# A change to a kernel

A Trainium2 kernel in raw Bass. Each change is traced through the code before it is run; then its result is given, and at the end why.

## The inputs

From the reference program:

~~~python
D_MODEL = 1024
BATCH = 1
SEQ = 512
DEPTH = 2
EPS = 1e-6
N_BRANCHES = 3
POOL_WINDOWS = (2, 4, 8, 16)
POOL_GROUP = 128
POOL_WIDTH = POOL_GROUP * len(POOL_WINDOWS)
SSM_GROUP = 16
SSM_GROUPS = 32
SSM_WIDTH = SSM_GROUP * SSM_GROUPS
SSM_STATE = 64
HEAD_DIM = 64
HEADS_PER_GROUP = 4
ATTN_PATTERNS = ((128, 1), (512, 4), (2048, 16))
ATTN_HEADS = HEADS_PER_GROUP * len(ATTN_PATTERNS)
ATTN_WIDTH = ATTN_HEADS * HEAD_DIM
ATTN_OUT = HEADS_PER_GROUP * HEAD_DIM
ATTN_BLOCK = 128
ROPE_THETA = 10000.0
IN_SPLITS = (POOL_WIDTH, SSM_WIDTH, ATTN_WIDTH, ATTN_WIDTH, ATTN_WIDTH, N_BRANCHES * D_MODEL)
IN_COLS = sum(IN_SPLITS)
PEER_HEADS = 8
PEER_NKEYS = 128
PEER_EXPERTS = PEER_NKEYS * PEER_NKEYS
PEER_QDIM = 256
PEER_TOPK = 16
PEER_CHUNK = 128
kernel_name = "hybrid_pool_s5_dilated_attn_peer"
F32 = jnp.float32
~~~

The reference program's inputs, by name, type and shape:

~~~text
x: float32 [1, 512, 1024]
positions: int32 [1, 512]
norm1_g: float32 [2, 1024]
w_in: float32 [2, 1024, 6400]
pool_w: float32 [2, 4, 128, 128]
pool_scale: float32 [2, 512]
pool_proj: float32 [2, 512, 1024]
ssm_a_re: float32 [2, 32, 64]
ssm_a_im: float32 [2, 32, 64]
ssm_log_dt: float32 [2, 32]
ssm_b_re: float32 [2, 32, 64, 16]
ssm_b_im: float32 [2, 32, 64, 16]
ssm_c_re: float32 [2, 32, 16, 64]
ssm_c_im: float32 [2, 32, 16, 64]
ssm_d: float32 [2, 512]
ssm_glu: float32 [2, 512, 1024]
ssm_proj: float32 [2, 512, 1024]
attn_proj: float32 [2, 256, 1024]
w_out: float32 [2, 1024, 1024]
norm2_g: float32 [2, 1024]
peer_wq: float32 [2, 1024, 2048]
peer_k1: float32 [2, 128, 128]
peer_k2: float32 [2, 128, 128]
peer_u: float32 [2, 16384, 1024]
peer_v: float32 [2, 16384, 1024]
final_g: float32 [1024]
~~~

## The kernel

This version passes the check below. Parts that the changes do not touch are left out, as marked.

~~~python
import math
from collections import deque
from contextlib import ExitStack
import numpy as np
import concourse.bass as bass
from concourse import mybir
F32 = mybir.dt.float32
I32 = mybir.dt.int32
U32 = mybir.dt.uint32
ALU = mybir.AluOpType
ACT = mybir.ActivationFunctionType
AX = mybir.AxisListType
P = 128
L = 512
D = 1024
DEPTH = 2
KD = D // P
NT = L // P
EPS = 1e-6
N = 256
STAGES = 2 * DEPTH
CH = N // 4
POOL_WINDOWS = (2, 4, 8, 16)
PAIRS = 16
HEAD = 64
SLOTS = 4
SCALE = HEAD ** -0.5
NEG = -1e30
LOWEST = -3.0e38
HIST = 16
BLK = 8 * P
RING = 6
PH = 8
TOPK = 16
NKEYS = 128
EXPERTS = NKEYS * NKEYS
PICKS = PH * TOPK
TILES = DEPTH * NT
NU = 6
NV = 6
GROUP = 8
LAG = 12
V_AHEAD = 4
DIAGS = 4
V_G1, V_G2, V_PSCALE, V_D4, V_ARE, V_AIM, V_END = 0, 8, 16, 20, 36, 52, 68
TWO_PI_HI = 6.28125
TWO_PI_MID = 0.0019350051879882812
TWO_PI_LO = 2 * math.pi - TWO_PI_HI - TWO_PI_MID
ROUND = 1.5 * 2.0 ** 23
PI_SAFE = 3.1415925
# ... lines 51 to 53 left out
    def __init__(self, eng, sem):
        self.eng, self.sem, self.n = eng, sem, 0
    def step(self, ins):
        ins.then_inc(self.sem, 1)
        self.n += 1
    def settle(self):
        if self.n:
            self.eng.wait_ge(self.sem, self.n)
    def link(self, ins):
        self.step(ins)
        self.settle()
# ... lines 65 to 81 left out
def attention_order(u, att, fill):
    out = []
    for n, (T, h) in enumerate(att):
        out += [("att_s", u, T, h, g) for g in range(3)] + [("att_e", u, T, h)]
        if n:
            out.append(("att_o", u) + att[n - 1])
        out += fill[n]
        out += [("att_p", u, T, h, part) for part in range(att_parts(T))]
    return out + [("att_o", u) + att[-1]]
def merge_order(u, later=()):
    out = []
    for mm in range(4):
        for b in range(3):
            out += [("branch", u, mm, b), ("gate", u, mm, b)]
    return out + [("out", u, i) for i in range(4)] + list(later) + [("mean", u, 1)]
def query_order(u):
    out = [("htok", u, 0, 0), ("htok", u, 0, 1)]
    for h in range(PH):
        out += [("wq", u, h), ("score", u, h), ("top", 2 * u, h), ("settle", 2 * u, h)]
    for h in range(PH):
        out += [("top", 2 * u + 1, h), ("settle", 2 * u + 1, h)]
    return out + [("htok", u, 1, 0), ("htok", u, 1, 1)]
def stage_order(u):
    out = [("squares", u, 0), ("mean", u, 0), ("ssm_u", u, 0), ("ssm_u", u, 1)]
    out += [("inject", u)] if u % 2 else []
    out += [(kind, u, i) for kind in ("q", "k", "v") for i in range(3)]
    att = [(2 * (u % 2) + T, h) for T in range(2) for h in range(SLOTS)]
    fill = [[("ssm_x", u, 0), ("ssm_x", u, 1)], [("ssm_y", u, 0)], [("ssm_x", u, 2), ("ssm_x", u, 3)], [("ssm_y", u, 1)],
            [("pool_u", u, 0), ("pool_u", u, 1), ("windows", u)], [("glu_gate", u, 0), ("glu_val", u, 0)],
            [("glu_gate", u, 1), ("glu_val", u, 1)], [("mix", u, 0), ("mix", u, 1)]]
    return out + attention_order(u, att, fill) + merge_order(u) + query_order(u)
def att_parts(T):
    return -(-att_blocks(T) // 4)
def att_blocks(T):
    return 2 * (T + 1) + (2 if T else 1)
def att_columns(T):
    w, near = (T + 1) * P, (2 if T else 1) * P
    return ((w, near), (0, w), (w + near, w))
CHAIN = {
# ... lines 121 to 125 left out
    "settle": ("DVE", "ACT"), "angles": ("DVE", "ACT"), "masks": ("PE", "DVE"), "pa": ("DVE", "ACT"), "pb": ("DVE",), "pd": ("DVE",), "ptb": ("DVE",), "pca": ("DVE",),
    "ptab": ("DVE",), "tb": ("PE", "ACT"), "wt": ("PE", "ACT", "DVE"), "drain": ("DVE", "PE", "DVE"), "store": ("DVE",),
}
RINGED = ("mean", "ssm_u", "ssm_x", "ssm_y", "q", "k", "v", "att_s", "att_p", "att_o", "pool_u", "mix", "glu_gate", "glu_val",
          "branch", "gate", "out", "wq", "score", "htok", "tb", "wt")
def weight_of(item, part):
    kind, eng = item[0], CHAIN[item[0]][part]
    if eng == "PE":
        T = item[2] if kind in ("att_s", "att_p", "att_o") else 0
        return {"mean": (8, .45), "ssm_x": (8, .2), "ssm_y": (24, .2), "att_s": (2, .5), "att_p": (4, .25),
                "att_o": (att_blocks(T), .25), "mix": (2, .45), "glu_gate": (8, .45), "glu_val": (8, .45),
                "branch": (8 if item[-1] < 2 else 4, .45) if kind == "branch" else 0, "score": (4, .25), "htok": (4, .2),
                "tb": (4, .2), "wt": (16, .25), "masks": (2, .2), "drain": (8, .2)}.get(kind, (16, .45))
    if eng == "ACT":
        return {"squares": (4, .6), "mean": (1, .5), "ssm_u": (16, .29), "ssm_y": (16, .29), "q": (4, .6), "k": (4, .6),
                "att_e": (1, 1.0), "att_o": (1, .3), "mix": (2, .4), "out": (1, .6), "pa": (2, .3), "wt": (3, .4),
                "settle": (1, .2), "angles": (2, .5)}.get(kind, (1, .65))
    return {"mean": (9, .5), "ssm_x": (22, .42), "inject": (6, .17), "q": (3, .7), "k": (3, .7), "att_s": (1, .6),
            "att_e": (2, .2), "windows": (13, .7), "glu_val": (1, .7), "gate": (2, .7), "out": (1, .7), "top": (30, .35),
            "settle": (3, .2), "angles": (12, .5), "masks": (10, .2), "pa": (45, .2), "pb": (44, .2), "pd": (8, .7), "ptb": (18, .7), "pca": (24, .7), "ptab": (75, .3),
            "wt": (4, .25), "drain": (2, .7)}.get(kind, (1, .3))
def final_part(kind):
    return len(CHAIN[kind]) - 1
def prior(item):
    kind, u = item[0], item[1]
    end = lambda *it: (it, final_part(it[0]))
    if kind == "squares":
        return [end("drain", 2 * u - 4 + i) for i in range(2)] if u >= 2 else []
    if kind == "mean":
        return [end("squares", u, 0)] if item[2] == 0 else [end("out", u, i) for i in range(4)]
    if kind == "ssm_x":
        ready = [end("ssm_u", u, item[2] // 2)] + ([end("inject", u)] if u % 2 else [])
# ... lines 158 to 162 left out
    if kind in ("ssm_u", "q", "k", "v", "pool_u"):
# ... lines 164 to 177 left out
    if kind in ("glu_gate", "glu_val"):
# ... lines 179 to 200 left out
    if kind in ("pd", "ptab"):
        return [end("pb", u)]
    if kind in ("ptb", "pca"):
# ... lines 204 to 209 left out
def freeing_part(item):
    return {"q": 2, "k": 2, "mean": 1, "gate": 2, "out": 1, "wt": 2}.get(item[0], 1)
def whole_order():
    out = first_order()
    for u in range(1, STAGES):
        out += stage_order(u)
    return out
ORDER = whole_order()
RING_UNITS = [item for item in ORDER if item[0] in RINGED]
UNIT = {item: n for n, item in enumerate(RING_UNITS)}
def bank_holder(n):
    item = RING_UNITS[n]
    if item[0] == "branch":
        return ("gate",) + item[1:], 2
    return item, freeing_part(item)
def ordinals(kinds):
    out = {}
    for item in ORDER:
        if item[0] in kinds:
            out[item] = len(out)
    return out
W_IN_MAIN = 3328
PIECE = {}
def layout():
    names = [("ssm_u", m) for m in range(4)] + [("q", m) for m in range(6)] + [("k", m) for m in range(6)]
    names += [("v", i) for i in range(6)] + [("pool_u", g) for g in range(4)] + [("mix",)]
    names += [("glu_gate", i) for i in range(2)] + [("glu_val", i) for i in range(2)]
    for mm in range(4):
        names += [("branch", mm, 0), ("branch", mm, 1), ("branch", mm, 2)]
    names += [("gate", m, b) for m in range(8) for b in range(3)]
    names += [("out", m) for m in range(8)] + [("wq", j) for j in range(16)]
    return {name: n for n, name in enumerate(names)}
LAYOUT = layout()
PIECES = len(LAYOUT)
PARS = ("tab0", "tb0", "tb1", "ca0", "ca1", "wt0", "tab1", "tb2", "tb3", "ca2", "ca3", "wt1")
def pieces_of(item):
    kind, u = item[0], item[1]
    if kind in ("ssm_u", "q", "k", "out", "pool_u"):
# ... lines 248 to 258 left out
    if kind in ("glu_gate", "glu_val"):
# ... lines 260 to 267 left out
def piece_list():
    out, at = [], {}
    for item in RING_UNITS:
        for name in pieces_of(item):
            at[(item[1], name)] = len(out)
            out.append((item[1], name, UNIT[item]))
    return out, at
PIECE_LIST, PIECE_AT = piece_list()
MIX_END = {u: UNIT[("mix", u, 1)] for u in range(STAGES)}
def ring_holders(item):
    out = []
    for name in pieces_of(item):
        c = PIECE_AT[(item[1], name)]
        if c >= RING:
            u, was, _ = PIECE_LIST[c - RING]
            if was[0] == "par" and was[1].startswith("tab"):
                out.append((("ssm_x", u, 2 * int(was[1][3]) + 1), 1))
    return out
SLOT_US = 3.3
FREE_US = 2.0
SOON = 24
def make_plan():
    slots, done = [], {}
    queue = {"ACT": deque(), "DVE": deque(), "TOP": deque(), "PREP": deque()}
    order, at, left = ORDER, 0, None
    u = v = 0
    end_of = {}
    shut = []
    def ready(keys, s):
        return all(k in done and done[k] < s for k in keys)
    def advance(item, part, s):
        done[(item, part)] = s
        chain = CHAIN[item[0]]
        if part + 1 < len(chain):
            enqueue(item, part + 1, s)
    def enqueue(item, part, s):
        eng = CHAIN[item[0]][part]
        if eng == "PE":
            shut.append((item, part, s))
            return
        if eng == "DVE" and item[0] in ("top", "settle"):
            eng = "TOP"
        elif eng == "DVE" and item[0] in ("pa", "pb", "pd", "ptb", "pca", "ptab"):
            eng = "PREP"
        queue[eng].append([item, part, weight_of(item, part)[0], s + 1])
    def read_before(item, s):
        if item[0] != "settle" or item[1] < 2:
            return True
        pick = PICKS * (item[1] - 2) + TOPK * item[2] + TOPK - 1
        return end_of.get(pick, s) + 4 < s
# ... lines 318 to 333 left out
    while at < len(order) or v < TILES * PICKS or any(queue.values()) or shut:
        slot = {"u": None, "v": None, "PE": [], "ACT": [], "DVE": []}
        chosen = (("settle", u // PICKS, u % PICKS // TOPK), 1 if u % GROUP == GROUP - 1 else 0)
        htok = (("htok", u // PICKS // 2, u // PICKS % 2, 1), 1)
        if u < TILES * PICKS and ready([chosen, htok], s):
            slot["u"] = u
        if v < u and v // GROUP * GROUP + GROUP <= u and (v // GROUP * GROUP + GROUP - 1) in end_of \
                and s - end_of[v // GROUP * GROUP + GROUP - 1] >= LAG - GROUP + 1 + v % GROUP:
            slot["v"] = v
        busy = slot["u"] is not None or slot["v"] is not None
        pe = SLOT_US - (1.75 if slot["v"] is not None else 0.05) if busy else FREE_US
        dve = max(0.45, SLOT_US - (1.45 if slot["u"] is not None else 0)) if busy else FREE_US
        act = SLOT_US - 0.6 if busy else FREE_US
        for job in list(shut):
            if job[2] < s:
                slot["PE"].append((job[0], job[1], 0))
                pe -= 1.6
                advance(job[0], job[1], s)
                shut.remove(job)
        while at < len(order) and pe > 0:
            item = order[at]
# ... lines 355 to 389 left out
                enqueue(("drain", tile), 0, s)
# ... lines 391 to 395 left out
PLAN = make_plan()
def gather_order():
    out = []
    for s, slot in enumerate(PLAN):
        if slot["u"] is not None:
            out.append((s, "u", slot["u"]))
        if slot["v"] is not None:
            out.append((s - V_AHEAD, "v", slot["v"]))
    return [(table, pick) for _, table, pick in sorted(out)]
GATHERS = gather_order()
def trunk(nc, x_cm, positions, inv_freq, weights, keys, vecs, log_dt, ssm_bc, pool_edge, table_u, table_v, final_g, out_cm):
    par = nc.dram_tensor("ssm_par", (DEPTH * len(PARS) * P, BLK), F32)
    with ExitStack() as ctx:
        def sb(name, shape, dt=F32):
            return ctx.enter_context(nc.sbuf_tensor(name, shape, dt))
        def sem(name):
            return ctx.enter_context(nc.semaphore(name))
        xT = sb("xT", [P, KD, L])
        cosT = sb("cosT", [P, L])
        sinT = sb("sinT", [P, L])
# ... lines 416 to 434 left out
        TEMP = 9536
        temp = sb("temp", [P, TEMP])
        def tcut(at, n):
            assert at + n <= TEMP, (at, n)
            return temp[:, at:at + n]
# ... lines 440 to 465 left out
        HEAP = 21440
        heap = sb("heap", [P, HEAP])
        used = [0]
        def hcut(n):
            used[0] += n
            assert used[0] <= HEAP, used[0]
            return heap[:, used[0] - n:used[0]]
        rows_u = hcut(NU * D).rearrange("p (j d) -> p j d", d=D)
        rows_v = hcut(NV * D).rearrange("p (j d) -> p j d", d=D)
# ... lines 475 to 477 left out
        tile_sum = hcut(D)
        diag = hcut(DIAGS * P).rearrange("p (j c) -> p j c", c=P)
# ... lines 480 to 498 left out
        w_st = hcut(3 * GROUP).rearrange("p (i k) -> p i k", i=3)
        prep_at = [0]
        def pcut(n):
            prep_at[0] += n
            assert prep_at[0] <= HEAP, prep_at[0]
            return heap[:, prep_at[0] - n:prep_at[0]]
# ... lines 505 to 516 left out
        ps = ctx.enter_context(nc.psum_tensor("ps", [P, 8, 512], F32))
# ... lines 518 to 577 left out
        v_landed = [sem(f"v_landed{j}") for j in range(NV)]
        v_free = [sem(f"v_free{j}") for j in range(NV)]
        dotted = sem("dotted")
        gelued = sem("gelued")
        weighed = sem("weighed")
        diag_ready = sem("diag_ready")
        sum_joined = sem("sum_joined")
        sum_turned = sem("sum_turned")
# ... lines 586 to 588 left out
        ROPED = ordinals(("q", "k"))
        MASKED = ordinals(("att_s",))
        SOFT = ordinals(("att_e",))
        TURNED = ordinals(("att_p",))
        ATT_O = ordinals(("att_o",))
        GATES = ordinals(("gate",))
        SPUN = ordinals(("ssm_x",))
        NORMS = ordinals(("mean",))
        def norm_of(u, which):
            return NORMS[("mean", u, which)] if u < STAGES else 2 * STAGES + which
        def pe_pick(v):
            return True
        def pe_count(v):
            return v
        def pe_pick_at(n):
            return n
        def wait_summed(eng, v):
            eng.wait_ge(v_free[v % NV], v // NV + 1)
        def bank(item):
            return UNIT[item] % 4
        def piece(u, name, at, n):
            return ring[:, PIECE_AT[(u, name)] % RING, at:at + n]
        def run_sp(sp):
            sp.dma_start(xT[:, :, 0:N], x_cm[:, 0, :].rearrange("p (k t) -> p k t", t=N)).then_inc(x_landed[0], 16)
            sp.dma_start(vec[:], vecs).then_inc(small_landed, 16)
# ... lines 614 to 616 left out
            for c, (u, name, n) in enumerate(PIECE_LIST):
                layer = u // 2
                if c >= RING:
                    was_u, was, unit = PIECE_LIST[c - RING]
                    if was[0] == "par" and was[1].startswith("tab"):
                        sp.wait_ge(spun, SPUN[("ssm_x", was_u, 2 * int(was[1][3]) + 1)] + 1)
                    elif was[0] == "mix":
                        sp.wait_ge(tiles_done, MIX_END[was_u] + 1)
                    else:
                        sp.wait_ge(tiles_done, unit + 1)
                if name[0] == "par":
                    k = PARS.index(name[1])
                    sp.wait_ge(par_stored[k], (32 if name[1].startswith("tab") else 16) * (layer + 1))
                    sp.dma_start(ring[:, c % RING, :], par[bass.ts(layer * len(PARS) + k, P), :]).then_inc(w_landed[c % RING], 16)
                else:
                    wide_n = 512 if name[0] == "mix" or (name[0] == "branch" and name[2] == 2) else BLK
# ... lines 633 to 636 left out
                if u % 2 == 1 and u + 1 < STAGES and name == ("wq", 15):
                    sp.wait_ge(tiles_done, UNIT[("score", u, PH - 1)] + 1)
                    sp.dma_start(keysT[:], keys[bass.ts(layer + 1, P), :]).then_inc(keys_landed, 16)
            for half in range(2):
# ... lines 641 to 648 left out
        def run_pool(pool):
# ... lines 650 to 669 left out
            def blocks(layer):
                pool.wait_ge(bc_landed, 16 * (layer + 1))
                for g in range(2):
                    part, cols = slice(64 * g, 64 * g + 64), slice(16 * g, 16 * g + 16)
                    st.step(pool.tensor_copy(b_blk[part, :, :, cols], bc_in[part, 0:2, :, :]))
                    st.step(pool.tensor_copy(c_blk[part, 0, :, cols], bc_in[part, 2, :, :]))
                    st.step(pool.tensor_scalar(c_blk[part, 1, :, cols], bc_in[part, 3, :, :], -1.0, None, ALU.mult))
                st.settle()
                pool.sem_inc(blocks_ready, 1)
# ... lines 679 to 713 left out
            for layer in range(1, DEPTH):
                pool.wait_ge(bbar_ready, layer)
                pool.dma_start(bc_in.rearrange("p s g c -> p (s g c)"), ssm_bc[bass.ts(layer, P), :]).then_inc(bc_landed, 16)
                pool.wait_ge(ca_ready, layer)
                pool.wait_ge(tiles_done, UNIT[("wt", layer - 1, 3)] + 1)
                blocks(layer)
                stores(layer)
# ... lines 721 to 723 left out
            def gather(table, rows, j, pick, landed):
                tile, k = pick // PICKS, pick % PICKS
                pool.indirect_dma_start(rows[:, j, :], None, table,
                                        bass.IndirectOffsetOnAxis(expert[:, tile % 2, k:k + 1], 0)).then_inc(landed, 16)
            for table, pick in GATHERS:
# ... lines 729 to 735 left out
                else:
                    if pick >= NV:
                        pool.wait_ge(v_free[j], pick // NV)
                    gather(table_v, rows_v, j, pick, v_landed[j])
        def run_pe(pe):
            def need(item):
                for name in pieces_of(item):
                    c = PIECE_AT[(item[1], name)]
                    pe.wait_ge(w_landed[c % RING], 16 * (c // RING + 1))
            def unit(item):
                n = UNIT[item]
                if n >= 4:
                    pe.wait_ge(bank_free[n % 4], n // 4)
                need(item)
                return n % 4
            def end(mm):
                mm.then_inc(tiles_done, 1)
            def dense(item, b, names, src, rows_n=8, width=N):
                u = item[1]
                for i, name in enumerate(names):
                    for k in range(rows_n):
                        mm = pe.matmul(ps[:, b, i * width:(i + 1) * width], piece(u, name, k * P, P), src[:, k, :],
                                       start=(k == 0), stop=(k == rows_n - 1))
                        if i == len(names) - 1 and k == rows_n - 1:
                            end(mm)
                        yield
            def emit(item, part):
                kind, u = item[0], item[1]
                if kind == "drain":
                    tile = item[1]
                    pe.wait_ge(sum_joined, 2 * (tile + 1))
                    for c in range(8):
                        mm = pe.transpose(ps[:, 4 + 2 * (tile % 2) + c // 4, (c % 4) * P:(c % 4 + 1) * P],
# ... lines 769 to 792 left out
                elif kind == "out":
                    pe.wait_ge(gate_used, GATES[("gate", u, 3, 2)] + 1)
                    yield from dense(item, b, pieces_of(item), merged)
                elif kind == "wq":
# ... lines 797 to 819 left out
                elif kind == "ssm_y":
                    i = item[2]
                    pe.wait_ge(spun, SPUN[("ssm_x", u, 2 * i + 1)] + 1)
                    for mm_ in range(2):
                        for a in range(4):
# ... lines 825 to 835 left out
                elif kind == "att_s":
                    _, _, T, h, g = item
                    m, part_ = 2 * g + h // 2, slice(HEAD * (h % 2), HEAD * (h % 2) + HEAD)
                    pe.wait_ge(roped, max(ROPED[("q", u, m // 2)], ROPED[("k", u, m // 2)]) + 1)
                    query = qT[part_, m, (T % 2) * P:(T % 2 + 1) * P]
                    first = max(T - 1, 0) * P if g == 0 else 0
# ... lines 842 to 844 left out
                elif kind == "att_p":
                    _, _, T, h, part_ = item
                    pe.wait_ge(weigh_ready, SOFT[("att_e", u, T, h)] + 1)
                    for j in range(4 * part_, min(4 * part_ + 4, att_blocks(T))):
                        mm = pe.matmul(ps[:, b, (j % 4) * P:(j % 4 + 1) * P], srow[:, j * P:(j + 1) * P], weigh_d,
# ... lines 850 to 853 left out
                elif kind == "att_o":
                    _, _, T, h = item
                    pe.wait_ge(p_copied, TURNED[("att_p", u, T, h, att_parts(T) - 1)] + 1)
                    pe.wait_ge(v_ready, 3 * (u + 1))
                    blocks = [(1, t) for t in range(T + 1)] + ([(0, T - 1)] if T else []) + [(0, T)] + [(2, t) for t in range(T + 1)]
# ... lines 859 to 943 left out
                        for s in range(2):
                            mm = pe.matmul(ps[0:32, b, a * P + 32:(a + 1) * P], tb_all[:, pair, s, 3, :],
                                           ca_all[:, pair, s, 0:3, :].rearrange("p j c -> p (j c)"), start=(s == 0), stop=(s == 1))
                            yield
                    end(mm)
                else:
                    raise ValueError(item)
            def sum_pick(v):
                tile, k = v // PICKS, v % PICKS
                pe.wait_ge(diag_ready, pe_count(v) + 1)
                pe.wait_ge(v_landed[v % NV], 16 * (v // NV + 1))
                if k == 0 and tile >= 2:
                    pe.wait_ge(x_home, 2 * (tile - 1))
                for half in range(2):
                    mm = pe.matmul(ps[:, 4 + 2 * (tile % 2) + half, :], diag[:, pe_count(v) % DIAGS, :],
                                   rows_v[:, v % NV, half * 512:(half + 1) * 512], start=(k == 0), stop=(k == PICKS - 1))
                mm.then_inc(v_free[v % NV], 1)
            live = {}
            for slot in PLAN:
                if slot["v"] is not None and pe_pick(slot["v"]):
                    sum_pick(slot["v"])
                for item, part, count in slot["PE"]:
                    work = live.setdefault(item, emit(item, part))
                    if count:
                        for _ in range(count):
                            next(work, None)
                    else:
                        for _ in work:
                            pass
# ... lines 973 to 979 left out
        def run_act(act):
            st = Steps(act, act_steps)
            def done_unit(item):
                act.wait_ge(tiles_done, UNIT[item] + 1)
                return bank(item)
            def squares(u, n):
                t0 = N * (u % 2)
                for i in range(4):
                    act.activation(hT[:, 2 * i:2 * i + 2, :], xT[:, 2 * i:2 * i + 2, t0:t0 + N], ACT.Square).then_inc(squares_done, 1)
                    yield
            def emit(item, part):
                kind, u = item[0], item[1]
                if kind == "squares":
# ... lines 993 to 996 left out
                    if u:
                        act.wait_ge(tiles_done, UNIT[("htok", u - 1, 1, 1)] + 1)
                    yield from squares(u, norm_of(u, 0))
                elif kind == "mean":
# ... lines 1001 to 1007 left out
                elif kind == "ssm_u":
                    b, i = done_unit(item), item[2]
                    if u and i == 0:
                        act.wait_ge(tiles_done, UNIT[("mix", u - 1, 1)] + 1)
                    for a in range(4):
                        for j in range(4):
# ... lines 1014 to 1020 left out
                elif kind == "ssm_y":
                    b, i = done_unit(item), item[2]
                    if u and i == 0:
                        act.wait_ge(gate_used, GATES[("gate", u - 1, 3, 2)] + 1)
                    for j in range(4):
                        for a in range(4):
# ... lines 1027 to 1116 left out
                elif kind == "wq":
                    b, h = done_unit(item), item[2]
                    n = PH * u + h
                    if h >= 2:
                        act.wait_ge(tiles_done, UNIT[("score", u, h - 2)] + 1)
                    act.copy(qh[:, h % 2, :, :].rearrange("p s t -> p (s t)"), ps[:, b, :]).then_inc(q_copied, 1)
                    act.wait_ge(q_copied, n + 1)
# ... lines 1124 to 1140 left out
                elif kind == "htok":
                    _, _, t, half = item
                    b = done_unit(item)
                    if u:
                        act.wait_ge(dotted, PICKS * (2 * u - 1 + t))
                    n = 4 * u + 2 * t + half
                    if n == 0:
# ... lines 1148 to 1152 left out
                elif kind == "settle":
                    h = item[2]
                    act.wait_ge(shifted, PH * u + h + 1)
                    gate = gates[:, u % 2, h * TOPK:(h + 1) * TOPK]
                    act.activation(gate, gate, ACT.Exp, accum_out=gate_s[:, u % 2, h:h + 1]).then_inc(exp_gate, 1)
                    yield
                elif kind == "angles":
# ... lines 1160 to 1188 left out
                        dst = wt_stage[32 * i:32 * i + 32, m // 2, 512 * (m % 2):512 * (m % 2) + 512].rearrange("p (a w) -> p a w", a=4)
                        src = ps[0:32, b, :].rearrange("p (a w) -> p a w", a=4)
                        ins = act.copy(dst[:, :, 32 * i + 32:P], src[:, :, 32:P - 32 * i])
                        if i == 2:
                            ins.then_inc(wt_copied, 1)
                        yield
                else:
                    raise ValueError(item)
            def diag_of(v):
                n, g = pe_count(v), v // GROUP
                act.wait_ge(weighed, g + 1)
                if n >= DIAGS:
                    wait_summed(act, pe_pick_at(n - DIAGS))
                act.activation(diag[:, n % DIAGS, :], ident[:], ACT.Copy,
                               scale=w_st[:, g % 3, v % GROUP:v % GROUP + 1]).then_inc(diag_ready, 1)
            live = {}
            for slot, after in zip(PLAN, PLAN[1:] + [{"v": None}]):
                g = slot["u"]
                if after["v"] is not None and pe_pick(after["v"]):
                    diag_of(after["v"])
                for item, part, count in slot["ACT"]:
                    work = live.setdefault(item, emit(item, part))
                    if count:
                        for _ in range(count):
                            next(work, None)
                    else:
                        for _ in work:
                            pass
# ... lines 1217 to 1222 left out
            for half in range(2):
                act.wait_ge(x_home, 2 * (TILES - 2 + 2 * half))
                if half == 0:
                    act.wait_ge(tiles_done, len(RING_UNITS))
                else:
                    act.wait_ge(out_stored, 16)
                for _ in squares(half, 0):
                    pass
                act.wait_ge(tiles_done, len(RING_UNITS) + half + 1)
                act.activation(rms[:], ps[:, half, 0:N], ACT.Sqrt, bias=eps[:, 0:1]).then_inc(root_done, 1)
        def run_dve(dve):
            st = Steps(dve, dve_steps)
            ts = Steps(dve, top_steps)
            def done_unit(item):
                dve.wait_ge(tiles_done, UNIT[item] + 1)
                return bank(item)
# ... lines 1239 to 1274 left out
            def tt(out, a, b, op):
                st.link(dve.tensor_tensor(out, a, b, op))
            S = lambda i: small[:, i, :]
# ... lines 1278 to 1359 left out
            def square(w_re, w_im, t0, t1):
                st.step(dve.tensor_tensor(t0, w_im, w_im, ALU.mult))
                st.link(dve.tensor_tensor(t1, w_re, w_im, ALU.mult))
                yield
                st.link(dve.tensor_tensor(w_re, w_re, w_re, ALU.mult))
                yield
                st.step(dve.tensor_tensor(w_re, w_re, t0, ALU.subtract))
                st.link(dve.tensor_tensor(w_im, t1, t1, ALU.add))
                yield
            def to_circle(w_re, w_im, t0, t1):
                st.step(dve.tensor_tensor(t0, w_re, w_re, ALU.mult))
                st.link(dve.tensor_tensor(t1, w_im, w_im, ALU.mult))
                yield
                tt(t0, t0, t1, ALU.add)
                yield
                st.link(dve.tensor_scalar(t0, t0, -0.5, 1.5, ALU.mult, ALU.add))
                yield
                st.step(dve.tensor_tensor(w_re, w_re, t0, ALU.mult))
                st.link(dve.tensor_tensor(w_im, w_im, t0, ALU.mult))
                yield
# ... lines 1380 to 1383 left out
                    dve.wait_ge(tiles_done, UNIT[("wt", layer - 1, 3)] + 1)
# ... lines 1385 to 1395 left out
            def prep_powers_in(layer):
                t = [wide[:, i, :].rearrange("p (g c) -> p g c", c=32) for i in range(2)]
                for j in (2, 1, 0):
                    yield from complex_scale(tb_all[:, :, 0, j, :], tb_all[:, :, 1, j, :], tb_all[:, :, 0, j + 1, :],
                                             tb_all[:, :, 1, j + 1, :], S(14), S(15), t[0], t[1])
                dve.sem_inc(tb_ready, 1)
            def prep_powers_out(layer):
                t = [wide[:, i, :].rearrange("p (g c) -> p g c", c=32) for i in range(2)]
                if layer:
                    for k in (3, 4, 9, 10):
                        dve.wait_ge(par_stored[k], 16 * layer)
                for j in range(4):
                    x_re, x_im = (c_blk[:, 0, :, :], c_blk[:, 1, :, :]) if j == 0 else (ca_all[:, :, 0, j - 1, :], ca_all[:, :, 1, j - 1, :])
                    yield from complex_scale(ca_all[:, :, 0, j, :], ca_all[:, :, 1, j, :], x_re, x_im, S(14), S(20), t[0], t[1])
                dve.sem_inc(ca_ready, 1)
# ... lines 1411 to 1427 left out
            def spin(item):
# ... lines 1429 to 1467 left out
                if m >= 2:
                    dve.wait_ge(tiles_done, UNIT[("ssm_y", u, m // 2 - 1)] + 1)
                if u % 2:
                    st.step(dve.tensor_copy(at[:, :, :, 0], carry[:, :, 4 * m:4 * m + 4]))
# ... lines 1472 to 1493 left out
                yield
            def inject(u):
                layer = u // 2
                p_re, p_im = poles[:, layer, 1, :], poles[:, layer, 2, :]
# ... lines 1498 to 1511 left out
            def windows(u):
# ... lines 1513 to 1515 left out
                E = HIST + N
# ... lines 1517 to 1539 left out
                        st.step(dve.tensor_tensor(head, head, edge[:, g, :], ALU.mult))
                        yield
                    st.settle()
                for g, win in enumerate(POOL_WINDOWS):
                    ins = dve.scalar_tensor_tensor(pool_in[:, g, HIST:E], of[g][:, g, HIST:E], 1.0 / win, pool_in[:, g, HIST:E],
                                                   ALU.mult, ALU.subtract)
                    if g == 3:
                        ins.then_inc(pooled, 1)
                    yield
            def angles():
                dve.wait_ge(pos_landed, 96)
                st.link(dve.tensor_copy(angle, posi))
                yield
                st.link(dve.tensor_scalar(angle, angle, freq, None, ALU.mult))
                yield
                yield from reduce_angle(angle, turns, ang_c, wrap)
                dve.sem_inc(angle_ready, 1)
            def masks():
                dve.wait_ge(modmask_done, 1)
                for i, mask in enumerate((mask4, mask16)):
                    for b in range(NT):
                        st.step(dve.tensor_scalar(mask[:, b * P:(b + 1) * P], ps[:, 4 + i, 0:P], -1.0, -NEG, ALU.add, ALU.mult))
                        yield
                st.settle()
                for i, mask in enumerate((mask4, mask16)):
                    st.step(dve.tensor_tensor(mask[:, (NT - 1) * P:], mask[:, (NT - 1) * P:], mask_near[:, P:2 * P], ALU.add))
                    yield
                st.settle()
                dve.sem_inc(masks_ready, 1)
# ... lines 1569 to 1636 left out
            def settle(tile, h):
# ... lines 1638 to 1645 left out
                if tile >= 2:
                    last = PICKS * (tile - 2) + TOPK * (h + 1) - 1
                    dve.wait_ge(v_landed[last % NV], 16 * (last // NV + 1))
                dve.tensor_scalar(expert[:, tile % 2, cols], expert_f[:, cols], float(tile // NT * EXPERTS), None,
                                  ALU.add).then_inc(picks_ready, 1)
                yield
            def scale(u, n, gain, dst):
                t0 = N * (u % 2)
                dve.wait_ge(root_done, n + 1)
                dve.reciprocal(rstd[:], rms[:]).then_inc(normed, 1)
                yield
                dve.wait_ge(normed, 9 * n + 1)
                for k in range(KD):
                    dve.scalar_tensor_tensor(dst[:, k, :], xT[:, k, t0:t0 + N], gain[:, k:k + 1], rstd[:], ALU.mult,
                                             ALU.mult).then_inc(normed, 1)
                    yield
            def emit(item, part):
# ... lines 1663 to 1672 left out
                elif kind in ("q", "k"):
# ... lines 1674 to 1677 left out
                    if kind == "q" and i == 0 and u:
                        dve.wait_ge(tiles_done, UNIT[("score", u - 1, PH - 1)] + 1)
                    two = lambda v: v.rearrange("p (m t) -> p m t", m=2)
                    over = lambda v: v[:, t0:t0 + N].unsqueeze(1).broadcast_to([P, 2, N])
# ... lines 1682 to 1690 left out
                elif kind == "att_s":
# ... lines 1692 to 1696 left out
                    if g == 0:
                        if n:
                            prev = [it for it, i in SOFT.items() if i == n - 1][0]
                            dve.wait_ge(tiles_done, UNIT[("att_p",) + prev[1:] + (att_parts(prev[2]) - 1,)] + 1)
                        st.settle()
                    first, width = att_columns(T)[g]
                    mask = (mask_near[:, 2 * P - width:], mask4[:, NT * P - width:], mask16[:, NT * P - width:])[g]
                    dve.tensor_tensor_reduce(srow[:, first:first + width], ps[:, b, 0:width], mask, 1.0, LOWEST,
                                             ALU.add, ALU.max, stats[:, n % 8, g:g + 1]).then_inc(masked, 1)
                    dve.wait_ge(masked, 4 * n + g + 1)
                    dve.sem_inc(bank_free[b], 1)
# ... lines 1708 to 1733 left out
                elif kind == "gate":
                    _, _, mm, br = item
                    n = GATES[item]
                    by = bank(("branch", u, mm, br))
                    dve.wait_ge(tiles_done, UNIT[("branch", u, mm, br)] + 1)
                    dve.wait_ge(gate_sig, n + 1)
                    to = merged[:, 2 * mm:2 * mm + 2, :].rearrange("p m t -> p (m t)")
                    if br == 0:
                        dve.tensor_tensor(to, ps[:, by, :], sig[:, n % 2, :], ALU.mult).then_inc(gate_used, 1)
                        yield
                        dve.wait_ge(gate_used, n + 1)
                        dve.sem_inc(bank_free[by], 1)
                    else:
# ... lines 1747 to 1751 left out
                        dve.wait_ge(gate_used, n)
                        dve.tensor_tensor(to, to, gated, ALU.add).then_inc(gate_used, 1)
                        yield
                        dve.wait_ge(gate_used, n + 1)
# ... lines 1756 to 1794 left out
                        yield
                    st.settle()
                    dve.sem_inc(wt_ready, 1)
                    dve.sem_inc(bank_free[b], 1)
                elif kind == "drain":
                    tile = item[1]
                    at = 4 + 2 * (tile % 2)
                    if part == 0:
                        wait_summed(dve, PICKS * (tile + 1) - 1)
                        if tile:
                            dve.wait_ge(sum_turned, tile)
                        for half in range(2):
                            dve.tensor_copy(tile_sum[:, half * 512:(half + 1) * 512], ps[:, at + half, :]).then_inc(sum_joined, 1)
                            yield
                    else:
                        dve.wait_ge(sum_turned, tile + 1)
                        t0 = (tile % NT) * P
                        for half in range(2):
                            dst = xT[:, 4 * half:4 * half + 4, t0:t0 + P]
                            dve.tensor_tensor(dst, dst, ps[:, at + half, :].rearrange("p (k c) -> p k c", k=4),
                                              ALU.add).then_inc(x_home, 1)
                            yield
                else:
                    raise ValueError(item)
            def dot(pick):
                tile, g = pick // PICKS, pick // GROUP
                if pick % PICKS == 0:
                    dve.wait_ge(h_copied, 2 * (tile + 1))
                if pick % GROUP == 0 and g >= 3:
                    dve.wait_ge(gelued, g - 2)
                dve.wait_ge(u_landed[pick % NU], 16 * (pick // NU + 1))
                row = rows_u[:, pick % NU, :]
                dve.tensor_tensor_reduce(row, row, h_tok[:, tile % 2, :], 1.0, 0.0, ALU.mult, ALU.add,
                                         act_st[:, g % 3, pick % GROUP:pick % GROUP + 1]).then_inc(dotted, 1)
            def weigh(g):
                tile, k = g * GROUP // PICKS, g * GROUP % PICKS
                h = k // TOPK
                dve.wait_ge(exp_gate, PH * tile + h + 1)
                share = gate_r[:, h:h + 1]
                if k % TOPK == 0:
                    st.link(dve.reciprocal(share, gate_s[:, tile % 2, h:h + 1]))
                dve.wait_ge(gelued, g + 1)
                dve.scalar_tensor_tensor(w_st[:, g % 3, :], gelu_st[:, g % 3, :], share, gates[:, tile % 2, k:k + GROUP], ALU.mult,
                                         ALU.mult).then_inc(weighed, 1)
            live = {}
            pending = deque()
            for n_slot, slot in enumerate(PLAN):
                if slot["u"] is not None:
                    dot(slot["u"])
                    if slot["u"] % GROUP == GROUP - 1:
                        pending.append((slot["u"] // GROUP, n_slot + 2))
                if pending and pending[0][1] <= n_slot:
                    weigh(pending.popleft()[0])
                for item, part, count in slot["DVE"]:
                    work = live.setdefault((item, part), emit(item, part))
                    if count:
                        for _ in range(count):
# ... lines 1852 to 1866 left out
            def _(sp):
                run_sp(sp)
            @block.gpsimd
            def _(pool):
                run_pool(pool)
            @block.tensor
            def _(pe):
                run_pe(pe)
            @block.scalar
            def _(act):
                run_act(act)
            @block.vector
            def _(dve):
                run_dve(dve)
def pack_weights(w_in, pool_w, pool_proj, ssm_glu, ssm_proj, attn_proj, w_out, peer_wq):
    def blocks(w, cols):
        part = w[:, cols]
        return part.reshape(-1, P, part.shape[1]).transpose(1, 0, 2).reshape(P, -1)
# ... lines 1885 to 1911 left out
def kernel(x, positions, norm1_g, w_in, pool_w, pool_scale, pool_proj, ssm_a_re, ssm_a_im, ssm_log_dt,
# ... lines 1913 to 1919 left out
    skips = lambda v: np.tile(v.reshape(DEPTH, PAIRS, 32).transpose(0, 2, 1), (1, 4, 1))
# ... lines 1921 to 1925 left out
    arrays = {
        "x_cm": a["x"][0].reshape(2, N, KD, P).transpose(3, 0, 2, 1).reshape(P, 2, KD * N),
        "positions": a["positions"].astype(np.int32).reshape(1, L),
        "inv_freq": np.tile(np.power(np.float32(10000.0), -np.arange(32, dtype=np.float32) / np.float32(32)), 4)
# ... lines 1930 to 1945 left out
    args = [nc.dram_tensor(k, v.shape, mybir.dt.from_np(v.dtype), kind="ExternalInput").ap() for k, v in arrays.items()]
    args.append(nc.dram_tensor("out_cm", (P, 2, KD * N), F32, kind="ExternalOutput").ap())
# ... lines 1948 to 1952 left out
~~~

## The check

Each version is built for the chip and then run in the instruction-level simulator with its race detector on. The run must end, and the outputs must be finite and agree with the reference within bounds. A version can fail by a data race, a semaphore race, a deadlock, NaN or inf, wrong values, a read of memory that it has not written, or a refusal by the build. The simulator fills memory that was never written with NaN and refuses most reads of bytes that still belong to an earlier tile.

## Change 1, to the kernel above

~~~diff
--- before.py
+++ after.py
@@ -132,18 +132,19 @@
     kind, eng = item[0], CHAIN[item[0]][part]
     if eng == "PE":
         T = item[2] if kind in ("att_s", "att_p", "att_o") else 0
-        return {"mean": (8, .45), "ssm_x": (8, .2), "ssm_y": (24, .2), "att_s": (2, .5), "att_p": (4, .25),
-                "att_o": (att_blocks(T), .25), "mix": (2, .45), "glu_gate": (8, .45), "glu_val": (8, .45),
-                "branch": (8 if item[-1] < 2 else 4, .45) if kind == "branch" else 0, "score": (4, .25), "htok": (4, .2),
-                "tb": (4, .2), "wt": (16, .25), "masks": (2, .2), "drain": (8, .2)}.get(kind, (16, .45))
+        return {"mean": (8, .43), "ssm_x": (8, .28), "ssm_y": (24, .28), "att_s": (1, .25 + .0017 * att_blocks(T) * 43), "att_p": (4, .28),
+                "att_o": (att_blocks(T), .28), "mix": (2, .43), "glu_gate": (8, .43), "glu_val": (8, .43),
+                "branch": (8 if item[-1] < 2 else 4, .43) if kind == "branch" else 0, "score": (4, .28), "htok": (4, .2),
+                "tb": (4, .2), "wt": (16, .28), "masks": (2, .3), "drain": (8, .2)}.get(kind, (16, .43))
     if eng == "ACT":
         return {"squares": (4, .6), "mean": (1, .5), "ssm_u": (16, .29), "ssm_y": (16, .29), "q": (4, .6), "k": (4, .6),
-                "att_e": (1, 1.0), "att_o": (1, .3), "mix": (2, .4), "out": (1, .6), "pa": (2, .3), "wt": (3, .4),
-                "settle": (1, .2), "angles": (2, .5)}.get(kind, (1, .65))
-    return {"mean": (9, .5), "ssm_x": (22, .42), "inject": (6, .17), "q": (3, .7), "k": (3, .7), "att_s": (1, .6),
-            "att_e": (2, .2), "windows": (13, .7), "glu_val": (1, .7), "gate": (2, .7), "out": (1, .7), "top": (30, .35),
-            "settle": (3, .2), "angles": (12, .5), "masks": (10, .2), "pa": (45, .2), "pb": (44, .2), "pd": (8, .7), "ptb": (18, .7), "pca": (24, .7), "ptab": (75, .3),
-            "wt": (4, .25), "drain": (2, .7)}.get(kind, (1, .3))
+                "att_e": (1, .25 + .0011 * att_blocks(item[2]) * P) if kind == "att_e" else 0, "att_o": (1, .3), "mix": (2, .4),
+                "out": (1, .6), "pa": (2, .3), "wt": (3, .4), "settle": (1, .2), "angles": (2, .5), "score": (2, .38)}.get(kind, (1, .65))
+    return {"mean": (9, .62), "ssm_x": (17, .43), "inject": (5, .2), "q": (3, .69), "k": (3, .69), "att_s": (1, .55),
+            "att_e": (2, .24), "windows": (13, .55), "glu_val": (1, .7), "gate": (2 if kind == "gate" and item[3] else 1, .7),
+            "out": (1, .7), "top": (22, .41), "settle": (3, .21), "angles": (12, .5), "masks": (10, .2), "pa": (45, .2),
+            "pb": (44, .2), "pd": (8, .6), "ptb": (18, .55), "pca": (24, .55), "ptab": (75, .3), "wt": (4, .29),
+            "drain": (2, .7)}.get(kind, (1, .3))
 def final_part(kind):
     return len(CHAIN[kind]) - 1
 def prior(item):
@@ -283,7 +284,7 @@
             if was[0] == "par" and was[1].startswith("tab"):
                 out.append((("ssm_x", u, 2 * int(was[1][3]) + 1), 1))
     return out
-SLOT_US = 3.3
+SLOT_US = 3.1
 FREE_US = 2.0
 SOON = 24
 def make_plan():
@@ -340,9 +341,10 @@
         if v < u and v // GROUP * GROUP + GROUP <= u and (v // GROUP * GROUP + GROUP - 1) in end_of \
                 and s - end_of[v // GROUP * GROUP + GROUP - 1] >= LAG - GROUP + 1 + v % GROUP:
             slot["v"] = v
+            slot["v_on"] = "DVE" if v % PICKS % 2 == 1 and v % PICKS < PICKS - 1 and not queue["TOP"] and at < len(order) and (v < PICKS or ready([(("drain", v // PICKS - 1), 1)], s)) else "PE"
         busy = slot["u"] is not None or slot["v"] is not None
-        pe = SLOT_US - (1.75 if slot["v"] is not None else 0.05) if busy else FREE_US
-        dve = max(0.45, SLOT_US - (1.45 if slot["u"] is not None else 0)) if busy else FREE_US
+        pe = SLOT_US - (1.75 if slot["v"] is not None and slot["v_on"] == "PE" else 0.05) if busy else FREE_US
+        dve = max(0.45, SLOT_US - (1.45 if slot["u"] is not None else 0) - (1.35 if slot["v"] is not None and slot["v_on"] == "DVE" else 0)) if busy else FREE_US
         act = SLOT_US - 0.6 if busy else FREE_US
         for job in list(shut):
             if job[2] < s:
@@ -403,6 +405,11 @@
             out.append((s - V_AHEAD, "v", slot["v"]))
     return [(table, pick) for _, table, pick in sorted(out)]
 GATHERS = gather_order()
+ON_DVE = [slot["v"] for slot in PLAN if slot["v"] is not None and slot["v_on"] == "DVE"]
+ON_PE = [slot["v"] for slot in PLAN if slot["v"] is not None and slot["v_on"] == "PE"]
+DVE_TURN = {v: n for n, v in enumerate(ON_DVE)}
+PE_TURN = {v: n for n, v in enumerate(ON_PE)}
+DVE_OF_TILE = [[v for v in ON_DVE if v // PICKS == tile] for tile in range(TILES)]
 def trunk(nc, x_cm, positions, inv_freq, weights, keys, vecs, log_dt, ssm_bc, pool_edge, table_u, table_v, final_g, out_cm):
     par = nc.dram_tensor("ssm_par", (DEPTH * len(PARS) * P, BLK), F32)
     with ExitStack() as ctx:
@@ -596,12 +603,6 @@
         NORMS = ordinals(("mean",))
         def norm_of(u, which):
             return NORMS[("mean", u, which)] if u < STAGES else 2 * STAGES + which
-        def pe_pick(v):
-            return True
-        def pe_count(v):
-            return v
-        def pe_pick_at(n):
-            return n
         def wait_summed(eng, v):
             eng.wait_ge(v_free[v % NV], v // NV + 1)
         def bank(item):
@@ -950,17 +951,17 @@
                     raise ValueError(item)
             def sum_pick(v):
                 tile, k = v // PICKS, v % PICKS
-                pe.wait_ge(diag_ready, pe_count(v) + 1)
+                pe.wait_ge(diag_ready, PE_TURN[v] + 1)
                 pe.wait_ge(v_landed[v % NV], 16 * (v // NV + 1))
                 if k == 0 and tile >= 2:
                     pe.wait_ge(x_home, 2 * (tile - 1))
                 for half in range(2):
-                    mm = pe.matmul(ps[:, 4 + 2 * (tile % 2) + half, :], diag[:, pe_count(v) % DIAGS, :],
+                    mm = pe.matmul(ps[:, 4 + 2 * (tile % 2) + half, :], diag[:, PE_TURN[v] % DIAGS, :],
                                    rows_v[:, v % NV, half * 512:(half + 1) * 512], start=(k == 0), stop=(k == PICKS - 1))
                 mm.then_inc(v_free[v % NV], 1)
             live = {}
             for slot in PLAN:
-                if slot["v"] is not None and pe_pick(slot["v"]):
+                if slot["v"] in PE_TURN:
                     sum_pick(slot["v"])
                 for item, part, count in slot["PE"]:
                     work = live.setdefault(item, emit(item, part))
@@ -1195,16 +1196,16 @@
                 else:
                     raise ValueError(item)
             def diag_of(v):
-                n, g = pe_count(v), v // GROUP
+                n, g = PE_TURN[v], v // GROUP
                 act.wait_ge(weighed, g + 1)
                 if n >= DIAGS:
-                    wait_summed(act, pe_pick_at(n - DIAGS))
+                    wait_summed(act, ON_PE[n - DIAGS])
                 act.activation(diag[:, n % DIAGS, :], ident[:], ACT.Copy,
                                scale=w_st[:, g % 3, v % GROUP:v % GROUP + 1]).then_inc(diag_ready, 1)
             live = {}
             for slot, after in zip(PLAN, PLAN[1:] + [{"v": None}]):
                 g = slot["u"]
-                if after["v"] is not None and pe_pick(after["v"]):
+                if after["v"] in PE_TURN:
                     diag_of(after["v"])
                 for item, part, count in slot["ACT"]:
                     work = live.setdefault(item, emit(item, part))
@@ -1546,6 +1547,18 @@
                     if g == 3:
                         ins.then_inc(pooled, 1)
                     yield
+            def sum_pick(v):
+                tile, g, n = v // PICKS, v // GROUP, DVE_TURN[v]
+                dve.wait_ge(weighed, g + 1)
+                dve.wait_ge(v_landed[v % NV], 16 * (v // NV + 1))
+                w = w_st[:, g % 3, v % GROUP:v % GROUP + 1]
+                if v == DVE_OF_TILE[tile][0]:
+                    if tile:
+                        dve.wait_ge(sum_turned, tile)
+                    dve.tensor_scalar(tile_sum, rows_v[:, v % NV, :], w, None, ALU.mult).then_inc(v_free[v % NV], 1)
+                else:
+                    wait_summed(dve, ON_DVE[n - 1])
+                    dve.scalar_tensor_tensor(tile_sum, rows_v[:, v % NV, :], w, tile_sum, ALU.mult, ALU.add).then_inc(v_free[v % NV], 1)
             def angles():
                 dve.wait_ge(pos_landed, 96)
                 st.link(dve.tensor_copy(angle, posi))
@@ -1801,10 +1814,17 @@
                     at = 4 + 2 * (tile % 2)
                     if part == 0:
                         wait_summed(dve, PICKS * (tile + 1) - 1)
-                        if tile:
+                        mine = DVE_OF_TILE[tile]
+                        if mine:
+                            wait_summed(dve, mine[-1])
+                        elif tile:
                             dve.wait_ge(sum_turned, tile)
                         for half in range(2):
-                            dve.tensor_copy(tile_sum[:, half * 512:(half + 1) * 512], ps[:, at + half, :]).then_inc(sum_joined, 1)
+                            to = tile_sum[:, half * 512:(half + 1) * 512]
+                            if mine:
+                                dve.tensor_tensor(to, to, ps[:, at + half, :], ALU.add).then_inc(sum_joined, 1)
+                            else:
+                                dve.tensor_copy(to, ps[:, at + half, :]).then_inc(sum_joined, 1)
                             yield
                     else:
                         dve.wait_ge(sum_turned, tile + 1)
@@ -1839,6 +1859,8 @@
             live = {}
             pending = deque()
             for n_slot, slot in enumerate(PLAN):
+                if slot["v"] in DVE_TURN:
+                    sum_pick(slot["v"])
                 if slot["u"] is not None:
                     dot(slot["u"])
                     if slot["u"] % GROUP == GROUP - 1:
~~~

### Trace

1. The hunks, in order.
 - `weight_of`: plan costs and counts (`att_s`, `ssm_x`, `top`, `gate`, `score`).
 - `SLOT_US` falls from 3.3 to 3.1.
 - `make_plan`: adds `slot["v_on"]` and the PE/DVE budgets that go with it.
 - New lists `ON_DVE`, `ON_PE`, `DVE_TURN`, `PE_TURN`, `DVE_OF_TILE`; the `pe_pick` helpers go.
 - PE `sum_pick` and ACT `diag_of`: `diag` slots and `diag_ready` counts now go by `PE_TURN`.
 - A DVE `sum_pick`: reads `rows_v`, `w_st`; writes `tile_sum`; increments `v_free`.
 - Drain part 0: adds PSUM into `tile_sum`, or copies as before.
 - DVE loop: issues `sum_pick` before `dot`.

2. Weights. The lookups are guarded: `item[3]` is read only for `gate`, and `item[2]` for `att_e` only there. Counts decide how many `next` calls fall in a slot. Can a smaller count, such as `att_s` PE going from 2 to 1, drop instructions? The PE `shut` path appends `(job[0], job[1], 0)`, and count 0 runs `for _ in work: pass`, so the PE generator is exhausted before its part is advanced. The code that schedules ACT and DVE counts is left out; both consumers print the same exhaust branch. A larger count is harmless because `next(work, None)` has a default.

3. Names and None. `slot["v"] in PE_TURN` with None is False, and the sentinel `{"v": None}` is covered. `v_on` is set in the same branch as `v`, so both list comprehensions find it. The `sum_pick` in `run_dve` is local and does not collide with the one in `run_pe`.

4. PSUM group. `v % PICKS % 2 == 1 and v % PICKS < PICKS - 1` keeps k=0 and k=127 on PE. Thus `start=(k == 0)` and `stop=(k == PICKS - 1)` are still issued. Tile 0 may run k=0,2,4,...,126,127 on PE, with k=1,3,...,125 on DVE. The sum is split between bank pair 4/5 (6/7 for odd tiles) and `tile_sum`, with each pick counted once.

5. `diag`. Suppose the PE picks are 0,2,4,6,8: turns 0..4. `diag_of(8)` has n=4, slot 0, and waits for `ON_PE[0]`=0, meaning `v_free[0] >= 1`, which PE increments after its second matmul. PE waits `diag_ready >= 5` for turn 4. ACT emits in plan order, so counts and slots agree. Skipped picks need no diagonal.

6. `v_free`, two incrementers. Even slots stay PE-only, since v%6 keeps v's parity; odd slots may see both. Can pick v+6 bump `v_free[j]` before pick v? For v=1 and 7: pool's gather of 7 waits `v_free[1] >= 1`, then `v_landed[1]` reaches 32, and only then does the consumer of 7 run. Increments on one j are chained through the gather, so `v//NV + 1` has one meaning. Two engines sharing the semaphore leaves no ambiguity.

7. DVE accumulation. The first DVE pick of a tile overwrites by `tensor_scalar(tile_sum, ..., ALU.mult)`, so no uninitialised bytes are read. The next, for example v=3, waits for `ON_DVE[0]`=1: `v_free[1] >= 1`. That closes the same-engine read-after-write, which the Trainium skill's VectorE page says needs a semaphore despite DRAIN. `w_st` is covered by `weighed >= g+1`. `weigh` is issued two slots after the group's last dot, and v comes at least five after, so DVE waits on something earlier in its own stream. Three `w_st` slots: group g is last read about 12 slots after its end, while `weigh(g+3)` comes at least 26 after. The operands are all SBUF fp32 starting at partition 0, and the scalar is [P,1]; no quadrant mismatch.

8. Tile boundary. For tile 1 the first DVE pick waits `sum_turned >= 1`, PE's signal that `tile_sum` was transposed. Can this wait block a drain behind it on DVE? The plan admits DVE only if `("drain", 0), 1` is done in an earlier slot; DVE part 0 then precedes it too. No cycle. If no pick is admitted, `mine` is empty and the old copy path keeps its `sum_turned` wait.

9. Drain. It waits pick 127 (PE, `v_free[1] >= 22`) and `mine[-1]`, say 125 (`v_free[5] >= 21`). The first covers the matmuls, since MATMULs complete in program order by the TensorE page; the second covers `tile_sum`. The `tensor_tensor` takes one PSUM input only. `sum_joined` still rises by 2 per tile, and the next tile's matmuls use the other bank pair.

10. Heap overlay. `tile_sum` shares `heap` with the `pcut` views, and its first write now comes at an early pick instead of the first drain. It follows `v_landed`, so it follows the pool's first gathers into the same heap. The gate before those gathers is left out, so how far that ordering reaches is not printed.

11. Deadlock through gathers. Gather v is keyed s_v-4 and waits pick v-6, about slot s_v-6; DVE there needs only earlier gathers. One place needs care: `settle(tile >= 2)` waits `v_landed` of tile-2's last pick of the head. `read_before` allows settle at end+5, while that pick's gather needs pick v-6 at about end+6. On DVE that would sit behind the settle. `not queue["TOP"]` sends picks to PE while any top or settle is queued. The gap remaining is the last head: settle(3,7) at exactly end+5 empties TOP, and pick 249 could go to DVE at end+6. That needs the plan to be limited by picks right there. Rough budgets (PE about 390 µs a stage, tops about 144 µs on DVE) put the last settle near or after that point. The deciding lines of `make_plan` are left out, so this stays possible rather than shown.

12. Weighing. No data race, count error or illegal operand shows. The riskiest new access is the running `tile_sum`, closed by `wait_summed(dve, ON_DVE[n - 1])` and `sum_turned`. The only live danger is the narrow settle/gather cycle of step 11, possible only on a particular plan. The forecast is a pass, with deadlock second.

Verdict before the run: it passes the check (chance of passing: 63 in 100).

### Result

The version passed the check. It also gave the right result on a Trainium2 chip.

## Why change 1 passed

A near version deadlocked:

~~~text
DeadlockException: Deadlock detected!
simulate(): machine quiescent with 9 timeline(s) still parked — deadlock:
  Core 0: ACT waits for DVE, DVE waits for PE, PE waits for ACT.
  Core 0: ACT is stuck at I-19405 (Activation, kernel.py:1222): dotted (Sem197) is 141 and must be >= 144. DVE I-32686 (ISA, kernel.py:1847) would add 1, but comes 2 instructions after I-25816, where DVE is stuck; 882 more instructions would add to it.
  Core 0: DVE is stuck at I-25816 (TensorScalarPtr, kernel.py:1558): sum_turned (Sem202) is 0 and must be >= 1. PE I-11856 (Matmult, kernel.py:769) would add 1, but comes 28 instructions after I-11824, where PE is stuck; 7 more instructions would add to it.
[cut]
~~~

From that version to this one:

~~~diff
--- before.py
+++ after.py
@@ -342,5 +342,5 @@
                 and s - end_of[v // GROUP * GROUP + GROUP - 1] >= LAG - GROUP + 1 + v % GROUP:
             slot["v"] = v
-            slot["v_on"] = "DVE" if v % PICKS % 2 == 1 and v % PICKS < PICKS - 1 and not queue["TOP"] and at < len(order) else "PE"
+            slot["v_on"] = "DVE" if v % PICKS % 2 == 1 and v % PICKS < PICKS - 1 and not queue["TOP"] and at < len(order) and (v < PICKS or ready([(("drain", v // PICKS - 1), 1)], s)) else "PE"
         busy = slot["u"] is not None or slot["v"] is not None
         pe = SLOT_US - (1.75 if slot["v"] is not None and slot["v_on"] == "PE" else 0.05) if busy else FREE_US
~~~

The easiest break is the first vector pick of a later tile. DVE `sum_pick` then runs `dve.wait_ge(sum_turned, tile)` in program order, while the matching `drain` needs DVE part 0, then PE's transposes. The guard is `(v < PICKS or ready([(("drain", v // PICKS - 1), 1)], s))`: drain part 1 must already be planned in an earlier slot, and a shut PE part has count 0, so it is emitted whole. Otherwise the pick goes to PE.

The near version lacks only that term. DVE parks at a `TensorScalarPtr` with `sum_turned` 0, needing 1: the first vector pick of tile 1. That is likely pick 129: its earliest slot is six after group 16 ends at pick 135, hence beside `dot(141)`, and `sum_pick` precedes `dot`. `dotted` is indeed 141. ACT needs 144, the end of group 17. PE waits for ACT, with the transpose that raises `sum_turned` 28 instructions later; which ACT product PE lacks is cut.

The rule comes from the code and the message: a wait in an engine's in-order stream must not precede work on which its own producer depends. Inside a tile, `wait_summed(dve, ON_DVE[n - 1])` orders the running sum.

The trace in hindsight. The forecast was right. Step 8 decided it: it asked whether the `sum_turned` wait could block a drain behind it and closed that with the `ready` term, the very line that separates the near version. Step 11 is too narrow: it gives the gap as settle(3,7) alone, but `query_order` ends every stage on head 7 of an odd tile, and settle(5,7) with pick 505 has the same shape. Step 2 claims more than is printed: the `shut` path shows count 0 only for PE parts that pass through `enqueue`, such as drain part 1, and the lines that take `att_s` from `order` are left out. The recounts hold: `v_free` 22 for pick 127 and 21 for pick 125, `v_landed` 32 for pick 7, `w_st` reads 12 slots after a group against `weigh(g+3)` 26 after. Step 10 rested on left-out gather gates and step 11 on left-out `make_plan` lines. The pass settles both for this plan: no race on the heap, and no cycle of settle(3,7) with pick 249, nor of settle(5,7) with pick 505. Step 11's narrow window stays open for other plans.

To carry over. When a planner may move work onto another in-order engine and that work opens with a wait, check that the plan places the signal's producer, and everything on that engine the producer needs, in earlier slots.
